# A change to a kernel

A Trainium2 kernel in raw Bass. Each change is traced through the code before it is run; then its result is given, and at the end why.

## The inputs

From the reference program:

~~~python
D_MODEL = 1024
BATCH = 1
SEQ = 256
DEPTH = 2
N_A_LAYERS = DEPTH // 2
N_B_LAYERS = DEPTH - N_A_LAYERS
POOL_WINDOWS = (2, 4, 8, 16)
N_POOL_GROUPS = len(POOL_WINDOWS)
POOL_GROUP = D_MODEL // N_POOL_GROUPS
HEAD_DIM = 64
N_HEADS = D_MODEL // HEAD_DIM
MOBA_BLOCK = 256
MOBA_TOPK = 3
Q_BLOCK = 128
NUM_BUCKETS = 32
MAX_DISTANCE = 128
D_FF = -(-8 * D_MODEL // (3 * 256)) * 256
EPS = 1e-6
DEPTH_2 = 1
F32 = jnp.float32
RMS_EPS = 1e-6
N_ATTN_HEADS = 8
ATTN_HEAD_DIM = 64
ATTN_W = N_ATTN_HEADS * ATTN_HEAD_DIM
IDX_HEADS = 16
IDX_DIM = 32
IDX_Q = IDX_HEADS * IDX_DIM
TOPK_MAX = 256
Q_BLOCK_2 = 64
N_BUCKETS = 32
RWKV_HEADS = 8
RWKV_HEAD = 64
RWKV_W = RWKV_HEADS * RWKV_HEAD
DECAY_LORA = 64
ICLR_LORA = 64
GATE_LORA = 128
RWKV_IN = 3 * RWKV_W + DECAY_LORA + ICLR_LORA + GATE_LORA
GN_EPS = 64e-5
RWKV_START = 3 * ATTN_W + IDX_Q + IDX_DIM + IDX_HEADS
N_IN = RWKV_START + RWKV_IN + 2 * D_MODEL
N_EXPERTS = 64
N_GROUPS = 8
TOPK_GROUPS = 4
MOE_TOPK = 8
def setup_inputs(seed=0):
    out = dict(first_inputs(seed))
    for name, value in second_inputs(seed + 1).items():
        if name != "x":
            out[name + "_2"] = value
    return out
def setup_inputs(seed=0):
    import zlib
    import numpy as np
    out = dict(_drawn_inputs(seed))
    spreads = {}
    factors = {'norm1_g_2': 2.681,
     'k_k_2': 47.576,
     'k_a_2': 4.667,
     'lnx_g_2': 30.829,
     'lnx_b_2': 23.595,
     'final_g_2': 7.565,
     'norm2_g_2': 4.289}
    for name, (base, spread) in spreads.items():
        noise = np.random.default_rng([zlib.crc32(name.encode()), seed]).standard_normal(out[name].shape)
        drawn = base * np.exp(spread * noise) if base else spread * noise
        out[name] = jnp.asarray(drawn.astype(out[name].dtype))
    for name, factor in factors.items():
        out[name] = (out[name] * factor).astype(out[name].dtype)
    return out
~~~

## The kernel

This version passes the check below. Parts that the changes do not touch are left out, as marked.

~~~python
import math
from contextlib import ExitStack
import numpy as np
import concourse.bass as bass
from concourse import mybir
F32 = mybir.dt.float32
BF16 = mybir.dt.bfloat16
F32R = mybir.dt.float32r
I32 = mybir.dt.int32
ALU = mybir.AluOpType
ACT = mybir.ActivationFunctionType
AX_X = mybir.AxisListType.X
P = 128
T = 256
TB = T // P
D = 1024
KC = D // P
D_FF = 2816
FFN_CHUNKS = D_FF // P
# ... lines 20 to 29 left out
EXPERTS, GROUPS, TOP_GROUPS, MOE_TOPK, EXPERT_FF = 64, 8, 4, 8, 256
ROUTED_SCALE = 2.5
# ... lines 32 to 34 left out
TAKEN = -3e38
TILE = KC * P
SLOT = 3 * TILE
RING = 11
S_FFN1 = 0
S_KVQ = S_FFN1 + FFN_CHUNKS
S_ADA = S_KVQ + 8
S_O = S_ADA + 16
S_FFN2 = S_O + 3
# ... lines 44 to 54 left out
CAP = 64
PAIRS = EXPERTS // 2
QUADS = EXPERTS // 4
# ... lines 58 to 64 left out
VEC = {}
_n = 0
for _name, _w in VEC_PARTS:
    VEC[_name] = (_n, _n + _w)
    _n += _w
N_VEC = _n
# ... lines 71 to 87 left out
    two = lambda m: np.concatenate([m, m], 0)
# ... lines 89 to 115 left out
def build(nc, xT, vec, consts, selector, inv_count, pool_w, ws, rel, lora, router, router_bias, experts, out):
    bias_line = nc.dram_tensor("bias_line", (HEADS_1 + HEADS_2, SHIFTS, 2 * T), F32, kind="Internal").ap()
    dense_rows = nc.dram_tensor("dense_rows", (EXPERTS, T), F32, kind="Internal").ap()
    with ExitStack() as ctx:
        def sb(name, shape, dt=F32):
            return ctx.enter_context(nc.sbuf_tensor(name, shape, dt))
        def sem(name):
            return ctx.enter_context(nc.semaphore(name))
        ring_at = -(-nc.sbuf_base // 32) * 32
        ring = sb("ring", [P, RING * SLOT])
        scr_at = -(-nc.sbuf_base // 32) * 32
        scr = sb("scr", [P, 14600])
        x = sb("x", [P, KC, T])
        vecs = sb("vecs", [P, N_VEC])
        con = sb("con", [P, N_CONST])
        ones = sb("ones", [P, P])
        zeros = sb("zeros", [P, 512], BF16)
        rt = sb("rt", [P, T])
        rinv = sb("rinv", [P, T])
        small = sb("small", [P, 64])
        mod = sb("mod", [P, 48])
        scale1 = sb("scale1", [P, KC])
        scale2 = sb("scale2", [P, KC])
        relw = sb("relw", [BUCKETS + 1, HEADS_1 + HEADS_2])
        banks = ctx.enter_context(nc.psum_tensor("banks", [P, 8, 512], F32))
        B = [banks[:, i, :] for i in range(8)]
        def view(lo, *dims, base=scr):
            n = int(np.prod(dims))
            v = base[:, lo:lo + n]
            if len(dims) == 2:
                return v.rearrange("p (a b) -> p a b", a=dims[0])
            if len(dims) == 3:
                return v.rearrange("p (a b c) -> p a b c", a=dims[0], b=dims[1])
            return v
        def rounded(name, at, cols):
            return nc.alloc_sbuf_tensor_at(name, [P, cols], F32R, offset=at)[:]
        def slot(n):
            return ring[:, PLACE[n] * SLOT:(PLACE[n] + 1) * SLOT]
        def vcol(name, c):
            return vecs[:, VEC[name][0] + c:VEC[name][0] + c + 1]
# ... lines 156 to 158 left out
        headones = cst("headones")
        eps, gn_eps = small[:, 0:1], small[:, 1:2]
        h = view(0, KC, T)
        sq = view(2048, KC, T)
        hp, pw_b, pw_c = view(4352, KC, PAD + T), view(6528, KC, PAD + T), view(8704, KC, PAD + T)
# ... lines 164 to 170 stand in the diff
        act_lo = [rounded(f"act_lo{q}", scr_at + 4 * (4096 + T * q), T) for q in range(1)] + [rounded("act_lo1", scr_at + 4 * 5632, T)]
        slot_lo = [rounded(f"slot_lo{q}", ring_at + 4 * SLOT * q, SLOT) for q in range(RING)]
        hq = sq
        ex, pts = view(2048, 3, 384), view(3200, 2, 384)
        nmax, rsum, rrec = small[:, 2:8], small[:, 8:14], small[:, 14:20]
        q1, k1, v1, bias1 = view(4352, KC, T), view(6400, KC, T), view(8448, TB, D), view(10496, HEADS_1, T)
# ... lines 177 to 183 stand in the diff
        csil, csig = small[:, 20:28], small[:, 28:36]
        modrow = view(12032, 3, 512)
        line_sb, sel_sb = view(13952, 2 * T), view(0, 2 * T)
        q2, k2, v2, iqT = view(2048, AC, T), view(3072, AC, T), view(4096, TB, ATTN_W), view(5120, AC, T)
        ikr, iw = view(6144, T), view(6400, TB, IDX_HEADS)
        zr = view(6432, ZR, T + 1)
        sig_a, sig_r = view(10032, KC, T), view(12080, KC, T)
        o2, rw = view(0, AC, T), view(1024, AC, T)
        in_hi = slot_lo[4][:, 0:KC * T].rearrange("p (c t) -> p c t", c=KC)
        in_lo = kv_lo
        win_hi = [rounded(f"win_hi{q}", scr_at + 4 * (10032 + TILE * q), TILE) for q in range(4)]
        v2_cols = rounded("v2_hi", scr_at + 4 * 10032, 4 * TILE)
        v2_hi = v2_cols.rearrange("p (t c m) -> p t c m", t=4, c=KC)
        v2_lo_cols = rounded("v2_lo", ring_at + 4 * (SLOT * PLACE[S_WIN + 6] + 2 * TILE), 4 * TILE)
# ... lines 198 to 238 left out
        gathered_h = [view(7506 + 2048 * q, KC, 4 * CAP) for q in range(2)]
        pick = [rounded(f"pick{q}", scr_at + 4 * (11608 + 512 * q), TB * 4 * CAP).rearrange("p (a b) -> p a b", a=TB) for q in range(2)]
        spread = [rounded(f"spread{q}", scr_at + 4 * (13656 + T * q), T) for q in range(2)]
        ident_r = rounded("ident_r", scr_at + 4 * 14168, P)
        gate_hi, gate_lo = (rounded(n, scr_at + 4 * at, TB * EXPERTS).rearrange("p (a e) -> p a e", a=TB) for n, at in (("gate_hi", 14296), ("gate_lo", 14424)))
        slot_gate = [small[:, 56 + q:57 + q] for q in range(2)]
        sig_p, gated_p, act_p, act_pt = view(4352, T), view(4608, T), view(4864, T), view(5120, 2, P)
        out_hi = rounded("out_hi", scr_at + 4 * 5376, D)
        out_lo = rounded("out_lo", scr_at + 4 * 12632, D)
        sig_s, act_s = view(6432, T), view(6688, T)
        wb = view(5 * SLOT, UNITS, T, base=ring)
        weighted = view(9216, 2, T)
        landed = [sem(f"weights_landed{i}") for i in range(RING)]
        w_used = sem("weights_used")
        x_loaded, vec_loaded, const_loaded, sel_loaded, pool_loaded = (sem(s) for s in ("x_loaded", "vec_loaded", "const_loaded", "sel_loaded", "pool_loaded"))
# ... lines 254 to 260 stand in the diff
        csig_ready, csil_ready, mod_copied, mod_turned, mod_ready = (
            sem(s) for s in ("csig_ready", "csil_ready", "mod_copied", "mod_turned", "mod_ready"))
        out_ready, out_done = sem("out_ready"), sem("out_done")
        bias2_lora_loaded, router_loaded = sem("bias2_lora_loaded"), sem("router_loaded")
        idx_ready, relu_ready, relu_used = sem("idx_ready"), sem("relu_ready"), sem("relu_used")
        iw_turned, iw_ready = sem("iw_turned"), sem("iw_ready")
        shifted, lora_in, lora_out, decay_ready, iclr_ready = (
            sem(n) for n in ("shifted", "lora_in", "lora_out", "decay_ready", "iclr_ready"))
        kk_sq, kk_norm, bonus_in, bonus_used, head_sums_ready = (sem(n) for n in ("kk_sq", "kk_norm", "bonus_in", "bonus_used", "head_sums_ready"))
        tilde_ready, turned, turned_used = (sem(n) for n in ("tilde_ready", "turned", "turned_used"))
        pair_ready, pair_used, level_m, level_x, x_copied, level_d, inv_ready = (
            sem(n) for n in ("pair_ready", "pair_used", "level_m", "level_x", "x_copied", "level_d", "inv_ready"))
        rhs_ready, rhs_copied, u_ready, u_copied, g_ready, state_ready, y_ready, y_copied = (
            sem(n) for n in ("rhs_ready", "rhs_copied", "u_ready", "u_copied", "g_ready", "state_ready", "y_ready", "y_copied"))
        gn_sq, gn_rt, rw_ready = (sem(n) for n in ("gn_sq", "gn_rt", "rw_ready"))
        KK_SUM, BONUS_SUM, GN_SUM, GN_VAR = 1, 2, 3, 4
        br_ready, mixed_ready = sem("br_ready"), sem("mixed_ready")
        logits_ready, scores_ready, gates_ready, gates_turned, gates_copied, gates_stored = (
            sem(n) for n in ("logits_ready", "scores_ready", "gates_ready", "gates_turned", "gates_copied", "gates_stored"))
        shared_landed, shared_gated, tok_turned, tok_hi_ready, tok_lo_ready = (sem(n) for n in ("shared_landed", "shared_gated", "tok_turned", "tok_hi_ready", "tok_lo_ready"))
        mask_ready, rank_ready, beyond_ready, beyond_sum, flag_ready = (sem(n) for n in ("mask_ready", "rank_ready", "beyond_ready", "beyond_sum", "flag_ready"))
        gu_landed, down_landed = [sem(f"gu_landed{u}") for u in range(UNITS)], [sem(f"down_landed{u}") for u in range(UNITS)]
        pick_turned, spread_ready = sem("pick_turned"), sem("spread_ready")
        pick_ready, gather_ready, gather_copied = sem("pick_ready"), sem("gather_ready"), sem("gather_copied")
        pair_gu, pair_sig, pair_act, pair_turned, pair_act_t, pair_down, pair_hi, pair_lo, pair_spread = (
            sem(n) for n in ("pair_gu", "pair_sig", "pair_act", "pair_turned", "pair_act_t", "pair_down", "pair_hi", "pair_lo", "pair_spread"))
        unit_landed, wb_landed = [sem(f"unit_landed{u}") for u in range(UNITS)], [sem(f"wb_landed{u}") for u in range(UNITS)]
        unit_used, dense_gu, dense_sig, dense_step, dense_act = (sem(n) for n in ("unit_used", "dense_gu", "dense_sig", "dense_step", "dense_act"))
        h_hi_ready, h_lo_ready = sem("h_hi_ready"), sem("h_lo_ready")
        kvq_w_hi, kvq_w_lo, win_w_hi, win_w_lo = (sem(n) for n in ("kvq_weights_hi", "kvq_weights_lo", "win_weights_hi", "win_weights_lo"))
        gu_hi_ready, gu_lo_ready, down_hi_ready, down_lo_ready = (sem(n) for n in ("gu_hi_ready", "gu_lo_ready", "down_hi_ready", "down_lo_ready"))
        dve_step, act_step = sem("dve_step"), sem("act_step")
        block = ctx.enter_context(nc.Block())
        LHALF = NCH * AC // 2
        def level_bank(b0, half, col):
            return banks[:, b0 + 2 * half:b0 + 2 * half + 2, col:col + LHALF // 2 * CH].rearrange("p a (j t) -> p a j t", t=CH)
        def level_half(a, half):
            return a[:, half * LHALF:(half + 1) * LHALF, :].rearrange("p (j a) t -> p a j t", a=2)
        def four_heads(b0):
# ... lines 300 to 309 stand in the diff
        BR_GROUP = 48
        W_IW, W_IK, W_ZR, W_V, W_Q, W_GATE = 0, 5, 6, 20, 24, 32
        def win_hi_of(i):
            if W_V <= i < W_Q:
                return v2_cols[:, (i - W_V) * TILE:(i - W_V + 1) * TILE]
# ... lines 315 to 325 left out
        def load_toeplitz(eng, dst, first, heads, signal):
            for a in range(P // SHIFTS):
                start = first * SHIFTS * 2 * T + P - 1 - SHIFTS * a
                src = bass.AP(bias_line.tensor, start, [[2 * T - 1, SHIFTS], [SHIFTS * 2 * T, heads], [1, T]])
                eng.dma_start(dst[SHIFTS * a:SHIFTS * (a + 1)], src).then_inc(signal, 16)
        @block.sync
        def _(sp):
# ... lines 333 to 335 left out
            sp.dma_start(vecs[:], vec).then_inc(vec_loaded, 16)
# ... lines 337 to 340 left out
            for n in range(RING):
                if n == 2:
                    sp.wait_ge(line_copied, 1)
                    heads = HEADS_1 + HEADS_2
                    sp.dma_start(bias_line, line_sb[0:heads, :].unsqueeze(1).broadcast_to([heads, SHIFTS, 2 * T])).then_inc(line_stored, 16)
                    sp.dma_start(con[:], consts).then_inc(const_loaded, 16)
                load(n)
            with sp.Fori(1, S_TURNS // RING) as i:
                for s in range(RING):
                    sp.wait_ge(w_used, RING * i + (s + 1 - RING))
                    sp.dma_start(slot(s), ws[RING * i + s]).then_inc(landed[s], 16)
# ... lines 352 to 426 left out
        def _(pe):
            def wait_slot(n):
                pe.wait_ge(landed[PLACE[n]], 16 * LOADS[n])
            def norm_sum(k):
                for g in range(4):
                    pe.wait_ge(sq_ready, 4 * k + g + 1)
                    for c in (2 * g, 2 * g + 1):
                        mm = nc.tensor.matmul(B[6][:, 0:T], ones[:], sq[:, c, :], start=(c == 0), stop=(c == KC - 1))
                mm.then_inc(ss_ready, 1)
# ... lines 436 to 451 left out
            def ffn(base, k, done):
                clear_y()
                with pe.Fori(0, 2) as i:
                    for s in range(RING + 1):
                        if s < RING:
                            w, lo, bank = gu_hi[s % 2], slot_lo[PLACE[base + s]], B[4 + s % 2]
                            pe.wait_ge(gu_lo_ready, RING * i + (done + s + 1))
                            for half in range(2):
                                for c in range(KC):
                                    part = slice(half * TILE + c * P, half * TILE + (c + 1) * P)
                                    if s == 0 and half == 0:
                                        pe.wait_ge(h_lo_ready, H_PARTS[k] + c + 1)
                                    mm = three(bank[:, half * T:(half + 1) * T], w[:, part], lo[:, part], h_hi[:, c, :], h_lo[:, c, :], c == 0, c == KC - 1)
                            mm.then_inc(gu_ready, 1)
                        if s >= 1:
                            a = (s - 1) % 2
                            w, lo = down_hi[a], slot_lo[PLACE[base + s - 1]][:, 2 * TILE:]
                            pe.wait_ge(act_ready, RING * i + (done + s))
                            pe.wait_ge(down_lo_ready, RING * i + (done + s))
                            for c in range(KC):
                                part = slice(c * P, (c + 1) * P)
                                mm = three(B[c // 2][:, c % 2 * T:c % 2 * T + T], w[:, part], lo[:, part], act_hi[a], act_lo[a], False, False)
                            mm.then_inc(w_used, 1)
# ... lines 475 to 526 left out
            def proj_three(u, stationary, moving, ready=None, n=T):
# ... lines 528 to 530 left out
                for c in range(KC):
                    if ready is not None:
                        pe.wait_ge(h_lo_ready, ready + c + 1)
# ... lines 534 to 552 left out
            pe.wait_ge(csil_ready, 1)
            attention(HEADS_1, 0, q1, k1, v1, ex, pts, B[4:5], between=modulation)
            pe.wait_ge(o_copied, HEADS_1 // 2)
            for i in range(24, 32):
# ... lines 557 to 559 left out
                for c in range(KC):
                    mm = nc.tensor.matmul(B[dc // 2][:, dc % 2 * T:dc % 2 * T + T], w[:, c * P:(c + 1) * P], h[:, c, :], start=(c == 0), stop=(c == KC - 1))
                if dc % 2:
                    mm.then_inc(res_ready, 1)
            pe.wait_ge(res_ready, 4)
# ... lines 565 to 577 stand in the diff
            def head_sums(src, b0):
                for c in range(AC):
                    mm = nc.tensor.matmul(B[b0 + c // 2][:, c % 2 * T:c % 2 * T + T], headones, src[:, c, :], start=True, stop=True)
                return mm
            def low_rank(b0, lo, src, col):
                for c in range(AC):
                    mm = nc.tensor.matmul(B[b0 + c // 2][:, c % 2 * T:c % 2 * T + T], loraw[lo, col + c * P:col + (c + 1) * P], lo_t[lo, src, :], start=True, stop=True)
# ... lines 585 to 687 left out
            def products(b0, lhs, rhs, start, stop):
# ... lines 689 to 794 left out
            done = 2 * FFN_CHUNKS
# ... lines 796 to 800 left out
            def two_quads(i, n=None):
                first, last = n == 0, n == QUADS // 2 - 1
                shared_gu, shared_down = SHARED_GATE_UP.get(n, {}), SHARED_DOWN.get(n, {})
                for k in range(4):
# ... lines 805 to 818 left out
                    if more:
                        pe.wait_ge(pick_ready, 2 * i + (q + 2))
                        if k - 1 in shared_gu:
                            pe.wait_ge(act_ready, done + shared_gu[k - 1] + 1)
# ... lines 823 to 845 left out
                    if k in shared_down:
                        pe.wait_ge(act_ready, done + shared_down[k] + 1)
# ... lines 848 to 865 left out
                            mm = expert_down(unit((s - 1) // 2), (s - 1) % 2, act_f[:, (s - 1) % 2, :])
                            if s % 2 == 0:
                                mm.then_inc(unit_used, 1)
            norm_sum(7)
        @block.scalar
# ... lines 871 to 877 stand in the diff
                    if k == 0:
# ... lines 879 to 884 stand in the diff
                if k in (1, 3, 6):
                    load_table(ACT.Sigmoid)
# ... lines 887 to 907 stand in the diff
            def evacuate(u, dst, n=T, func=ACT.Copy):
                act.wait_ge(proj_ready, u + 1)
                nc.scalar.activation(dst, PROJ_BANKS[u % 3][:, 0:n], func).then_inc(proj_used, 1)
            def attention(heads, n0, oT, ex, pts, o_banks):
                for j in range(heads + 3):
# ... lines 913 to 917 left out
                    if 2 <= j <= heads + 1:
# ... lines 919 to 922 left out
                        nc.scalar.activation(pts[:, a % 2, :], B[2 + a % 2][:, 0:384], ACT.Copy).then_inc(pts_ready, 1)
                    if j >= 3 and j % 2 == 0:
                        a = (j - 3) // 2
                        act.wait_ge(o_ready, n0 + 2 * a + 2)
                        nc.scalar.activation(oT[:, a, :], o_banks[a % len(o_banks)][:, 0:T], ACT.Copy).then_inc(o_copied, 1)
            act.wait_ge(ones_ready, 1)
            load_table(ACT.Sqrt)
            act.wait_ge(line_ready, 1)
            nc.scalar.activation(line_sb[0:HEADS_1 + HEADS_2, :], B[7][0:HEADS_1 + HEADS_2, :], ACT.Copy).then_inc(line_copied, 1)
# ... lines 932 to 941 stand in the diff
                        act.wait_ge(landed[PLACE[S_KVQ + n // 3]], 16 * LOADS[S_KVQ + n // 3])
                lo = SLOT * PLACE[S_KVQ] + t0 * TILE
                nc.scalar.activation(dst, ring[:, lo:lo + nt * TILE], ACT.Copy).then_inc(kvq_w_hi, 1)
            first_parts(v_hi[0], 0, 2)
            norm_squares(2)
            for c in range(0, KC, 2):
                act.wait_ge(h_ready, H_BASE[2] + c + 2)
                nc.scalar.activation(kv_hi[:, c:c + 2, :], h[:, c:c + 2, :], ACT.Copy).then_inc(h_hi_ready, 1)
# ... lines 950 to 952 left out
            for g in range(V_PAIRS):
# ... lines 954 to 957 left out
                if g == V_PAIRS - 2:
                    keys_queries_parts(0)
                    keys_queries_parts(1)
                    act.wait_ge(h_ready, H_BASE[2] + 2 * KC)
                    for c in range(0, KC, 2):
                        nc.scalar.activation(hq_hi[:, c:c + 2, :], hq[:, c:c + 2, :], ACT.Copy).then_inc(h_hi_ready, 1)
            for n in range(KQ_TILES):
                if n + 2 < KQ_TILES:
                    keys_queries_parts(n + 2)
                evacuate(U_K1 + n, k1[:, n, :] if n < KC else q1[:, n - KC, :])
            attention(HEADS_1, 0, h, ex, pts, B[4:5])
            act.wait_ge(w_used, S_O)
# ... lines 970 to 978 stand in the diff
                nc.scalar.activation(dst, slot(n)[:, lo:hi], ACT.Copy).then_inc(win_w_hi, 1)
            def tile_part(i):
                first_part(win_hi_of(i), S_WIN + i // 3, i % 3 * TILE, (i % 3 + 1) * TILE)
            for i in range(3):
                tile_part(i)
            norm_squares(5)
            for c in range(0, KC, 2):
                act.wait_ge(h_ready, H_BASE[5] + c + 2)
                nc.scalar.activation(in_hi[:, c:c + 2, :], h[:, c:c + 2, :], ACT.Copy).then_inc(h_hi_ready, 1)
# ... lines 988 to 1001 left out
            for i, d in enumerate(dsts):
# ... lines 1003 to 1006 left out
                if i == LO_AT:
                    act.wait_ge(shifted, 2)
                    nc.scalar.activation(lo_t[0:64, 0, :], lo_t[0:64, 0, :], ACT.Tanh).then_inc(lora_in, 1)
                    nc.scalar.activation(lo_t[:, 1, :], lo_t[:, 1, :], ACT.Sigmoid).then_inc(lora_in, 1)
                if i == DECAY_AT:
                    act.wait_ge(lora_out, 1)
                    for c in range(AC):
                        nc.scalar.activation(b1[:, c, :], B[c // 2][:, c % 2 * T:c % 2 * T + T], ACT.Sigmoid, bias=vcol("decay_w0", c)).then_inc(act_step, 1)
# ... lines 1015 to 1019 left out
                    nc.scalar.activation(b1, b1, ACT.Exp, scale=-math.exp(-0.5)).then_inc(decay_ready, 1)
# ... lines 1021 to 1086 left out
            nc.scalar.activation(dense_t[0:EXPERTS, :], B[5][0:EXPERTS, 0:T], ACT.Copy).then_inc(gates_copied, 1)
            def copy_gathered(q, step, bank):
                nc.scalar.activation(gathered_h[q % 2][:, 2 * step:2 * step + 2, :], bank.rearrange("p (c s) -> p c s", c=2), ACT.Copy).then_inc(gather_copied, 1)
            for step in range(4):
                act.wait_ge(gather_ready, step + 1)
                copy_gathered(0, step, B[4 + step])
            def two_quads(i, n=None):
                first, last = n == 0, n == QUADS // 2 - 1
                shared_gu = SHARED_GATE_UP.get(n, {})
                for k in range(4):
                    q, more = k // 2, not (last and k >= 2)
                    act.wait_ge(pair_gu, 4 * i + (k + 1))
                    nc.scalar.activation(sig_p, B[4][:, 0:T], ACT.Sigmoid).then_inc(pair_sig, 1)
                    act.wait_ge(pick_turned, 4 * i + (k + 1))
                    nc.scalar.activation(spread[k % 2], B[6][:, 0:T], ACT.Copy)
                    for j in range(2):
                        ins = nc.scalar.activation(slot_gate[k % 2][CAP * j:CAP * (j + 1), :], B[6][CAP * j:CAP * (j + 1), T + j:T + j + 1], ACT.Copy)
                    ins.then_inc(spread_ready, 1)
# ... lines 1105 to 1108 left out
                    nc.scalar.activation(act_pt, B[7][:, 0:2 * P].rearrange("p (f s) -> p f s", f=2), ACT.Copy).then_inc(pair_act_t, 1)
# ... lines 1110 to 1112 left out
                    for half in range(2):
                        act.wait_ge(pair_down, 8 * i + (2 * k + half + 1))
                        nc.scalar.activation(out_hi[:, half * 512:(half + 1) * 512], B[6 + half], ACT.Copy).then_inc(pair_hi, 1)
                    if k in shared_gu:
                        act.wait_ge(gu_ready, 2 * FFN_CHUNKS + shared_gu[k] + 1)
                        nc.scalar.activation(sig_s, B[5][:, 0:T], ACT.Sigmoid).then_inc(sig_ready, 1)
# ... lines 1119 to 1125 left out
            with act.If(overflow > 0):
                with act.Fori(0, EXPERTS // UNITS) as i:
                    for s in range(2 * UNITS):
                        act.wait_ge(dense_gu, 2 * UNITS * i + (s + 1))
                        nc.scalar.activation(sig_f[:, s % 2, :], B[4 + s % 2][:, 0:T], ACT.Sigmoid).then_inc(dense_sig, 1)
            norm_squares(7)
        @block.vector
        def _(dve):
            steps = [0]
            def then(ins):
                steps[0] += 1
                ins.then_inc(dve_step, 1)
                dve.wait_ge(dve_step, steps[0])
            def norm_scale(k, weight, dst):
                dve.wait_ge(rt_ready, k + 1)
# ... lines 1141 to 1182 stand in the diff
                for b in range(4):
                    xb = x[:, 2 * b:2 * b + 2, :]
                    nc.vector.tensor_tensor(xb, B[b].rearrange("p (a t) -> p a t", a=2), xb, ALU.add).then_inc(x_ready, 1)
            def attention(heads, n0, bias, extra, ex):
                for j in range(heads + 1):
                    if j < heads:
# ... lines 1189 to 1192 left out
                        nc.vector.scalar_tensor_tensor(e[:, 0:T], b[:, 0:T], HEAD ** -0.5, bias[:, j, :], ALU.mult, ALU.add)
                        m = nc.vector.scalar_tensor_tensor(e[:, T:T + P], b[:, T:T + P], HEAD ** -0.5, bias[:, j, P:T], ALU.mult, ALU.add)
                        m.then_inc(s_used, 1)
                        dve.wait_ge(s_used, n0 + j + 1)
                        if extra is not None:
                            then(nc.vector.tensor_tensor(e, e, extra, ALU.add))
                        nc.vector.tensor_reduce(nmax[:, k:k + 1], e[:, 0:T], AX_X, ALU.max, negate=True)
                        nc.vector.tensor_reduce(nmax[:, k + 1:k + 2], e[:, T:T + P], AX_X, ALU.max, negate=True).then_inc(max_ready, 1)
                    if j >= 1:
                        a = j - 1
                        e, k = ex[:, a % 3, :], 2 * (a % 3)
                        dve.wait_ge(exp_ready, n0 + a + 1)
# ... lines 1205 to 1215 stand in the diff
            then(nc.vector.memset(gn_eps, GN_EPS))
            nc.vector.memset(hp[:, :, 0:PAD], 0.0).then_inc(ones_ready, 1)
            dve.wait_ge(vec_loaded, 16)
            norm_scale(0, lambda c: vcol("norm_mixer0", c), lambda c: hp[:, c, PAD:])
            dve.wait_ge(h_ready, KC)
            W = PAD + T
            then(nc.vector.tensor_tensor(pw_b[:, :, 1:W], hp[:, :, 1:W], hp[:, :, 0:W - 1], ALU.add))
            then(nc.vector.tensor_tensor(pw_c[:, 2:, 3:W], pw_b[:, 2:, 3:W], pw_b[:, 2:, 1:W - 2], ALU.add))
            then(nc.vector.tensor_tensor(pw_b[:, 4:, 7:W], pw_c[:, 4:, 7:W], pw_c[:, 4:, 3:W - 4], ALU.add))
            then(nc.vector.tensor_tensor(pw_c[:, 6:, 15:W], pw_b[:, 6:, 15:W], pw_b[:, 6:, 7:W - 8], ALU.add))
            dve.wait_ge(pool_loaded, 32)
            for g in range(4):
                win = (pw_b, pw_c)[g % 2][:, 2 * g:2 * g + 2, PAD:]
# ... lines 1229 to 1243 stand in the diff
                nc.vector.tensor_tensor(dst, ring[:, lo:lo + dst.shape[-1]], hi.bitcast(F32), ALU.subtract).then_inc(kvq_w_lo, 1)
            def value_parts(g):
                second_part(g, v_lo[g], v_hi[g % 2], 2 * TILE * g)
# ... lines 1247 to 1253 stand in the diff
                if c < KC:
                    for n in (c, c + 1):
                        nc.vector.scalar_tensor_tensor(h[:, n, :], x[:, n, :], vcol("kv_norm", n), rinv[:], ALU.mult, ALU.mult).then_inc(h_ready, 1)
                if c >= 4:
                    n = c - 4
                    dve.wait_ge(h_hi_ready, (KV_PARTS + n) // 2 + 1)
                    nc.vector.tensor_tensor(kv_lo[:, n:n + 2, :], h[:, n:n + 2, :], kv_hi[:, n:n + 2, :].bitcast(F32), ALU.subtract).then_inc(h_lo_ready, 2)
            value_parts(1)
            for c in range(KC):
                nc.vector.scalar_tensor_tensor(hq[:, c, :], x[:, c, :], vcol("norm_mixer1", c), rinv[:], ALU.mult, ALU.mult).then_inc(h_ready, 1)
            value_parts(2)
            value_parts(3)
            keys_queries_parts(0)
            keys_queries_parts(1)
            for c in range(0, KC, 2):
                dve.wait_ge(h_hi_ready, (HQ_PARTS + c) // 2 + 1)
                nc.vector.tensor_tensor(hq_lo[:, c:c + 2, :], hq[:, c:c + 2, :], hq_hi[:, c:c + 2, :].bitcast(F32), ALU.subtract).then_inc(h_lo_ready, 2)
            for n in range(2, KQ_TILES):
# ... lines 1272 to 1289 stand in the diff
                last = nc.vector.scalar_tensor_tensor(x[:, c, :], x[:, c, :], vcol("final_norm", c), rinv[:], ALU.mult, ALU.mult)
                if c % 2:
                    last.then_inc(x_ready, 1)
            def norm_modulated(k, scale, shift, parts=None):
                dve.wait_ge(rt_ready, k + 1)
                then(nc.vector.reciprocal(rinv[:], rt[:]))
                for c in range(KC + 1):
                    if c < KC:
                        nc.vector.scalar_tensor_tensor(h[:, c, :], x[:, c, :], scale[:, c:c + 1], rinv[:], ALU.mult, ALU.mult).then_inc(dve_step, 1)
                    if c:
                        dve.wait_ge(dve_step, steps[0] + c)
                        nc.vector.tensor_scalar(h[:, c - 1, :], h[:, c - 1, :], mod[:, shift + c - 1:shift + c], None, ALU.add).then_inc(h_ready, 1)
                    if parts is not None and c >= 4 and c % 2 == 0:
                        parts(c - 4)
                steps[0] += KC
            def input_parts(c):
                dve.wait_ge(h_hi_ready, (IN_PARTS + c) // 2 + 1)
                nc.vector.tensor_tensor(in_lo[:, c:c + 2, :], h[:, c:c + 2, :], in_hi[:, c:c + 2, :].bitcast(F32), ALU.subtract).then_inc(h_lo_ready, 2)
# ... lines 1308 to 1318 left out
            def shift_mixed(lo, hi):
                for c in range(lo, hi):
                    nc.vector.scalar_tensor_tensor(zs[:, c, :], zs[:, c, :], vcol("tshift_mu", c), zr[:, c, 1:], ALU.mult, ALU.add).then_inc(shifted, 1)
# ... lines 1322 to 1335 left out
            def top_keys(rounds):
                for it in range(rounds):
                    for qb in range(2):
                        last = nc.vector.max(top8[:, qb, :], work[:, parts[qb]])
                    then(last)
                    for qb in range(2):
                        last = nc.vector.match_replace(work[:, parts[qb]], top8[:, qb, :], work[:, parts[qb]], TAKEN)
# ... lines 1343 to 1351 left out
            def per_chunk(fn):
                for c in range(AC):
                    last = fn(c)
# ... lines 1355 to 1362 left out
            for c in range(AC):
                last = nc.vector.tensor_scalar(b2[:, c, :], b3[:, c, :], vcol("r_k", c), None, ALU.mult)
# ... lines 1365 to 1399 left out
            nc.vector.tensor_tensor(inv, pair_bank(0), every("first"), ALU.mult).then_inc(pair_used, 1)
# ... lines 1401 to 1460 left out
            def gated_residual(first, sem_of, gate):
                for b in range(4):
                    dve.wait_ge(sem_of, first + 2 * b + 2) if first is not None else None
                    for c in (2 * b, 2 * b + 1):
                        last = nc.vector.scalar_tensor_tensor(x[:, c, :], B[b][:, c % 2 * T:c % 2 * T + T], mod[:, gate + c:gate + c + 1], x[:, c, :], ALU.mult, ALU.add)
# ... lines 1466 to 1473 left out
            for tb in range(TB):
                for g in range(GROUPS):
                    last = nc.vector.max(grp8[:, tb, g, :], choice[:, tb, g * 8:(g + 1) * 8])
            then(last)
            then(nc.vector.tensor_tensor(gsum, grp8[:, :, :, 0], grp8[:, :, :, 1], ALU.add))
            for tb in range(TB):
                last = nc.vector.max(gwork[:, tb, :], gsum[:, tb, :])
            then(last)
            then(nc.vector.tensor_copy(gtop[:, :, 0:TOP_GROUPS], gwork[:, :, 0:TOP_GROUPS]))
            for tb in range(TB):
                last = nc.vector.match_replace(gwork[:, tb, :], gtop[:, tb, :], gsum[:, tb, :], TAKEN)
# ... lines 1485 to 1488 left out
            for tb in range(TB):
                last = nc.vector.max(gtop[:, tb, :], choice[:, tb, :])
            then(last)
            for tb in range(TB):
                last = nc.vector.match_replace(cwork[:, tb, :], gtop[:, tb, :], choice[:, tb, :], TAKEN)
# ... lines 1494 to 1499 left out
            for tb in range(TB):
                last = nc.vector.tensor_scalar(sel_e[:, tb, :], sel_e[:, tb, :], den[:, tb:tb + 1], ROUTED_SCALE, ALU.mult, ALU.mult)
# ... lines 1502 to 1511 left out
            def build_pick(buf, e):
                by_token = rank_e[:, :, e] if isinstance(e, slice) else rank_e[:, :, bass.ds(e, 4)]
                slots = cst("slots").unsqueeze(1).unsqueeze(1).broadcast_to([P, TB, 4, CAP])
                dst = pick[buf].rearrange("p a (e s) -> p a e s", e=4)
# ... lines 1516 to 1522 left out
            base = steps[0]
            def two_quads(i, n=None):
                first, last = n == 0, n == QUADS // 2 - 1
                shared_gu = SHARED_GATE_UP.get(n, {})
                for k in range(4):
# ... lines 1528 to 1537 left out
                    for half in range(2):
                        dve.wait_ge(pair_hi, 8 * i + (2 * k + half + 1))
                        part = (slice(None), slice(half * 512, (half + 1) * 512))
                        ins = nc.vector.tensor_tensor(out_lo[part], B[6 + half], out_hi[part].bitcast(F32), ALU.subtract)
# ... lines 1542 to 1555 left out
            with dve.If(overflow > 0):
                with dve.Fori(0, EXPERTS // UNITS) as i:
                    for s in range(2 * UNITS):
                        gu = B[4 + s % 2]
# ... lines 1560 to 1571 left out
            for c in range(KC):
                last = nc.vector.scalar_tensor_tensor(x[:, c, :], x[:, c, :], vcol("final_g", c), rinv[:], ALU.mult, ALU.mult)
# ... lines 1574 to 1591 left out
def columns(v):
    return np.asarray(v).reshape(-1, P).T
def layout(i):
    i = {k: np.asarray(v) for k, v in i.items()}
    vecs = {"norm_mixer0": i["norm_mixer"][0], "norm_mixer1": i["norm_mixer"][1], "norm_ffn0": i["norm_ffn"][0],
# ... lines 1597 to 1619 left out
    gu = np.concatenate([gate.reshape(n, KC, P, EXPERT_FF), up.reshape(n, KC, P, EXPERT_FF)], 3).transpose(0, 2, 1, 3).reshape(n, P, KC * 2 * EXPERT_FF)
# ... lines 1621 to 1645 left out
~~~

## The check

Each version is built for the chip and then run in the instruction-level simulator with its race detector on. The run must end, and the outputs must be finite and agree with the reference within bounds. A version can fail by a data race, a semaphore race, a deadlock, NaN or inf, wrong values, a read of memory that it has not written, or a refusal by the build. The simulator fills memory that was never written with NaN and refuses most reads of bytes that still belong to an earlier tile.

## Change 1, to the kernel above

~~~diff
--- before.py
+++ after.py
@@ -164,7 +164,8 @@
         icnt, poolw = view(10880, 4, T), view(11904, 4, 2, T)
         sig_f, gated, act_f = view(4352, 2, T), view(4864, 2, T), view(5376, 2, T)
         h_hi = rounded("h_hi", scr_at + 4 * 5888, KC * T).rearrange("p (c t) -> p c t", c=KC)
-        h_lo = rounded("h_lo", scr_at + 4 * 2048, KC * T).rearrange("p (c t) -> p c t", c=KC)
+        h_lo = rounded("h_lo", scr_at, KC * T).rearrange("p (c t) -> p c t", c=KC)
+        up_r = view(2048, T)
         gu_hi = [rounded(f"gu_hi{q}", scr_at + 4 * (7936 + 2 * TILE * q), 2 * TILE) for q in range(2)]
         down_hi = [rounded(f"down_hi{q}", scr_at + 4 * (12032 + TILE * q), TILE) for q in range(2)]
         act_hi = [rounded(f"act_hi{q}", scr_at + 4 * (14080 + T * q), T) for q in range(2)]
@@ -177,7 +178,7 @@
         kv_hi = rounded("kv_hi", scr_at + 4 * 4352, KC * T).rearrange("p (c t) -> p c t", c=KC)
         kv_lo = rounded("kv_lo", scr_at, KC * T).rearrange("p (c t) -> p c t", c=KC)
         hq_hi = slot_lo[PLACE[S_KVQ + 1]][:, 0:KC * T].rearrange("p (c t) -> p c t", c=KC)
-        hq_lo = h_lo
+        hq_lo = rounded("hq_lo", scr_at + 4 * 2048, KC * T).rearrange("p (c t) -> p c t", c=KC)
         v_hi = [rounded(f"v_hi{q}", scr_at + 4 * at, 2 * TILE) for q, at in enumerate((6400, 10496))]
         v_lo = [rounded(f"v_lo{g}", ring_at + 4 * (SLOT * PLACE[S_KVQ] + 2 * TILE * g), 2 * TILE) for g in range(KC // 2)]
         kq_hi = [slot_lo[PLACE[S_KVQ]][:, q * TILE:(q + 1) * TILE] for q in range(3)]
@@ -254,7 +255,7 @@
         sq_ready, ss_ready, rt_ready, h_ready, x_ready = (sem(s) for s in ("sq_ready", "ss_ready", "rt_ready", "h_ready", "x_ready"))
         ones_ready, line_ready, line_copied, line_stored, bias_loaded = (sem(s) for s in ("ones_ready", "line_ready", "line_copied", "line_stored", "bias_loaded"))
         pool_d, pool_y = sem("pool_d"), sem("pool_y")
-        gu_ready, sig_ready, act_ready = sem("gu_ready"), sem("sig_ready"), sem("act_ready")
+        gu_ready, gr_ready, sig_ready, act_ready = (sem(s) for s in ("gu_ready", "gr_ready", "sig_ready", "act_ready"))
         proj_ready, proj_used, res_ready = sem("proj_ready"), sem("proj_used"), sem("res_ready")
         s_ready, s_used, max_ready, exp_ready, p_ready, pt_ready, pts_ready, o_ready, o_copied = (
             sem(s) for s in ("s_ready", "s_used", "max_ready", "exp_ready", "p_ready", "pt_ready", "pts_ready", "o_ready", "o_copied"))
@@ -300,10 +301,12 @@
             return banks[:, b0:b0 + 2, 0:2 * CH].rearrange("p a (b t) -> p a b t", t=CH)
         def by_bank(a):
             return a.rearrange("p (a b) t -> p a b t", a=2)
-        H_BASE = [0, 8, 16, 32, 40, 40, 48, 56]
+        H_BASE = {2: 8, 5: 24, 6: 32}
         H_PARTS = {1: 0, 3: 3 * KC}
         KV_PARTS, HQ_PARTS, IN_PARTS = KC, 2 * KC, 4 * KC
         O2_PARTS, RW_PARTS, MIXED_PARTS = 5 * KC, 5 * KC + AC, 6 * KC
+        def mod_products(q):
+            return B[4 + q % 2][:, 16 * (q // 2):16 * (q // 2) + 12]
         PROJ_BANKS = [B[4], B[5], B[7]]
         U_V1, U_K1, U_Q1 = 0, 8, 16
         U_Z = 24
@@ -565,13 +568,14 @@
             pe.sem_inc(w_used, 3)
             pe.wait_ge(mod_copied, 4)
             for q in range(4):
+                if q == 2:
+                    norm_sum(3)
                 for j in range(3):
                     for t in range(4):
                         row = slice(32 * q, 32 * q + 1)
-                        mm = nc.tensor.matmul(B[4 + q][:, 4 * j + t:4 * j + t + 1], modrow[row, j, t * P:(t + 1) * P], ones[row, 0:1], start=True, stop=True)
+                        mm = nc.tensor.matmul(mod_products(q)[:, 4 * j + t:4 * j + t + 1], modrow[row, j, t * P:(t + 1) * P], ones[row, 0:1], start=True, stop=True)
             mm.then_inc(mod_turned, 1)
             pe.wait_ge(mod_ready, 1)
-            norm_sum(3)
             ffn(S_FFN2, 3, FFN_CHUNKS)
             norm_sum(4)
             norm_sum(5)
@@ -871,7 +875,7 @@
         def _(act):
             def load_table(func):
                 nc.scalar.activation(small[:, 60:61], eps, func)
-            def norm_squares(k):
+            def norm_squares(k, weight=None):
                 if k:
                     load_table(ACT.Sqrt)
                 for g in range(4):
@@ -879,6 +883,9 @@
                         act.wait_ge(x_loaded, 16)
                     else:
                         act.wait_ge(x_ready, 4 * (k - 1) + g + 1)
+                    if weight is not None:
+                        nc.scalar.activation(h_hi[:, 2 * g, :], x[:, 2 * g, :], ACT.Copy, scale=vcol(weight, 2 * g))
+                        nc.scalar.activation(h_hi[:, 2 * g + 1, :], x[:, 2 * g + 1, :], ACT.Copy, scale=vcol(weight, 2 * g + 1)).then_inc(h_hi_ready, 1)
                     nc.scalar.activation(sq[:, 2 * g:2 * g + 2, :], x[:, 2 * g:2 * g + 2, :], ACT.Square).then_inc(sq_ready, 1)
                 act.wait_ge(ss_ready, k + 1)
                 nc.scalar.activation(rt[:], B[6][:, 0:T], ACT.Sqrt, scale=1.0 / D, bias=eps).then_inc(rt_ready, 1)
@@ -887,21 +894,18 @@
             def ffn_start(base):
                 act.wait_ge(landed[PLACE[base]], 16 * LOADS[base])
                 nc.scalar.activation(gu_hi[0], slot(base)[:, 0:2 * TILE], ACT.Copy).then_inc(gu_hi_ready, 1)
-            def ffn(base, k, done):
+            def ffn(base, done):
                 def first_part(dst, s, lo, hi, signal):
                     nc.scalar.activation(dst, slot(base + s)[:, lo:hi], ACT.Copy).then_inc(signal, 1)
                 def split_gate_up(s, i):
                     act.wait_ge(landed[PLACE[base + s]], 16 * i + 16 * LOADS[base + s])
                     first_part(gu_hi[s % 2], s, 0, 2 * TILE, gu_hi_ready)
-                for c in range(0, KC, 2):
-                    act.wait_ge(h_ready, H_BASE[k] + c + 2)
-                    nc.scalar.activation(h_hi[:, c:c + 2, :], h[:, c:c + 2, :], ACT.Copy).then_inc(h_hi_ready, 1)
                 with act.Fori(0, 2) as i:
                     for s in range(RING):
                         if s + 1 < RING:
                             split_gate_up(s + 1, i)
-                        act.wait_ge(gu_ready, RING * i + (done + s + 1))
-                        nc.scalar.activation(sig_f[:, s % 2, :], B[4 + s % 2][:, 0:T], ACT.Sigmoid).then_inc(sig_ready, 1)
+                        act.wait_ge(gr_ready, RING * i + (done + s + 1))
+                        nc.scalar.activation(sig_f[:, s % 2, :], gated[:, s % 2, :], ACT.Sigmoid).then_inc(sig_ready, 1)
                         first_part(down_hi[s % 2], s, 2 * TILE, SLOT, down_hi_ready)
                     with act.If(i < 1):
                         split_gate_up(0, 1)
@@ -932,10 +936,10 @@
             norm_squares(0)
             act.wait_ge(pool_d, 4)
             ffn_start(S_FFN1)
-            norm_squares(1)
+            norm_squares(1, "norm_ffn0")
             act.wait_ge(vec_loaded, 16)
             nc.scalar.activation(csig, vecs[:, VEC["c"][0]:VEC["c"][1]], ACT.Sigmoid).then_inc(csig_ready, 1)
-            ffn(S_FFN1, 1, 0)
+            ffn(S_FFN1, 0)
             def first_parts(dst, t0, nt):
                 for n in range(t0, t0 + nt):
                     if n % 3 == 0:
@@ -970,9 +974,9 @@
             for q in range(4):
                 nc.scalar.activation(modrow[32 * q:32 * q + 1, :, :], banks[32 * q:32 * q + 1, 5:8, :], ACT.Copy).then_inc(mod_copied, 1)
             ffn_start(S_FFN2)
-            norm_squares(3)
+            norm_squares(3, "norm_ffn1")
             act.wait_ge(mod_turned, 1)
-            ffn(S_FFN2, 3, FFN_CHUNKS)
+            ffn(S_FFN2, FFN_CHUNKS)
             norm_squares(4)
             def first_part(dst, n, lo, hi):
                 act.wait_ge(landed[PLACE[n]], 16 * LOADS[n])
@@ -1141,42 +1145,48 @@
                 then(nc.vector.reciprocal(rinv[:], rt[:]))
                 for c in range(KC):
                     nc.vector.scalar_tensor_tensor(dst(c), x[:, c, :], weight(c), rinv[:], ALU.mult, ALU.mult).then_inc(h_ready, 1)
-            def ffn(base, done, k, weight, meanwhile=None):
+            def ffn(base, done, k, weight, residual_pair, h_free, columns=None, meanwhile=None):
                 def second_part(hi, s, lo, to, signal):
                     nc.vector.tensor_tensor(slot_lo[PLACE[base + s]][:, lo:to], slot(base + s)[:, lo:to], hi.bitcast(F32), ALU.subtract).then_inc(signal, 1)
                 def split_gate_up(s, i):
                     dve.wait_ge(gu_hi_ready, RING * i + (done + s + 1))
                     second_part(gu_hi[s % 2], s, 0, 2 * TILE, gu_lo_ready)
-                split_gate_up(0, 0)
+                for b in range(5):
+                    if b < 4:
+                        residual_pair(b)
+                    if b == 1:
+                        split_gate_up(0, 0)
+                        h_free()
+                    if b:
+                        dve.wait_ge(h_hi_ready, H_PARTS[k] // 2 + b)
+                        for c in (2 * b - 2, 2 * b - 1):
+                            nc.vector.scalar_tensor_tensor(h_lo[:, c, :], x[:, c, :], vcol(weight, c), h_hi[:, c, :].bitcast(F32), ALU.mult, ALU.subtract).then_inc(h_lo_ready, 1)
                 dve.wait_ge(rt_ready, k + 1)
                 then(nc.vector.reciprocal(rinv[:], rt[:]))
-                for c in range(0, KC + 4, 2):
-                    if c < KC:
-                        for n in (c, c + 1):
-                            nc.vector.scalar_tensor_tensor(h[:, n, :], x[:, n, :], weight(n), rinv[:], ALU.mult, ALU.mult).then_inc(h_ready, 1)
-                    if c >= 4:
-                        n = c - 4
-                        dve.wait_ge(h_hi_ready, (H_PARTS[k] + n) // 2 + 1)
-                        nc.vector.tensor_tensor(h_lo[:, n:n + 2, :], h[:, n:n + 2, :], h_hi[:, n:n + 2, :].bitcast(F32), ALU.subtract).then_inc(h_lo_ready, 2)
+                if columns is not None:
+                    columns()
                 act_raw = act_f[:, 0, :]
                 with dve.Fori(0, 2) as i:
                     for s in range(RING):
                         if s + 1 < RING:
                             split_gate_up(s + 1, i)
-                        dve.wait_ge(sig_ready, RING * i + (done + s + 1))
                         gu, a = B[4 + s % 2], s % 2
                         def step(n, ins):
                             ins.then_inc(dve_step, 1)
-                            dve.wait_ge(dve_step, 3 * RING * i + (steps[0] + 3 * s + n + 1))
-                        step(0, nc.vector.tensor_tensor(gated[:, a, :], gu[:, 0:T], sig_f[:, a, :], ALU.mult))
-                        step(1, nc.vector.tensor_tensor(act_raw, gated[:, a, :], gu[:, T:2 * T], ALU.mult))
-                        step(2, nc.vector.tensor_copy(act_hi[a], act_raw))
+                            dve.wait_ge(dve_step, 4 * RING * i + (steps[0] + 4 * s + n + 1))
+                        dve.wait_ge(gu_ready, RING * i + (done + s + 1))
+                        nc.vector.tensor_tensor(gated[:, a, :], gu[:, 0:T], rinv[:], ALU.mult).then_inc(gr_ready, 1)
+                        nc.vector.tensor_tensor(up_r, gu[:, T:2 * T], rinv[:], ALU.mult).then_inc(dve_step, 1)
+                        dve.wait_ge(sig_ready, RING * i + (done + s + 1))
+                        step(1, nc.vector.tensor_tensor(gated[:, a, :], gated[:, a, :], sig_f[:, a, :], ALU.mult))
+                        step(2, nc.vector.tensor_tensor(act_raw, gated[:, a, :], up_r, ALU.mult))
+                        step(3, nc.vector.tensor_copy(act_hi[a], act_raw))
                         nc.vector.tensor_tensor(act_lo[a], act_raw, act_hi[a].bitcast(F32), ALU.subtract).then_inc(act_ready, 1)
                         dve.wait_ge(down_hi_ready, RING * i + (done + s + 1))
                         second_part(down_hi[a], s, 2 * TILE, SLOT, down_lo_ready)
                     with dve.If(i < 1):
                         split_gate_up(0, 1)
-                steps[0] += 3 * FFN_CHUNKS
+                steps[0] += 4 * FFN_CHUNKS
                 if meanwhile is not None:
                     meanwhile()
                 dve.wait_ge(w_used, base + FFN_CHUNKS)
@@ -1205,11 +1215,10 @@
                         then(nc.vector.reciprocal(rrec[:, k:k + 2], rsum[:, k:k + 2]))
                         nc.vector.tensor_scalar(e[:, 0:T], e[:, 0:T], rrec[:, k:k + 1], None, ALU.mult)
                         nc.vector.tensor_scalar(e[:, T:T + P], e[:, T:T + P], rrec[:, k + 1:k + 2], None, ALU.mult).then_inc(p_ready, 1)
-            def residual(first):
-                for b in range(4):
-                    dve.wait_ge(res_ready, first + b + 1)
-                    xb = x[:, 2 * b:2 * b + 2, :]
-                    nc.vector.tensor_tensor(xb, B[b].rearrange("p (a t) -> p a t", a=2), xb, ALU.add).then_inc(x_ready, 1)
+            def attention_residual(b):
+                dve.wait_ge(res_ready, b + 1)
+                xb = x[:, 2 * b:2 * b + 2, :]
+                nc.vector.tensor_tensor(xb, B[b].rearrange("p (a t) -> p a t", a=2), xb, ALU.add).then_inc(x_ready, 1)
             nc.vector.memset(ones[:], 1.0)
             nc.vector.memset(zeros[:], 0.0)
             nc.vector.memset(eps, EPS)
@@ -1229,15 +1238,12 @@
                 hg = h[:, 2 * g:2 * g + 2, :]
                 then(nc.vector.tensor_tensor(hg, win, icnt[:, g:g + 1, :].broadcast_to([P, 2, T]), ALU.mult))
                 nc.vector.tensor_tensor(hg, hg, hp[:, 2 * g:2 * g + 2, PAD:], ALU.subtract).then_inc(pool_d, 1)
-            for g in range(4):
+            def pool_residual(g):
                 dve.wait_ge(pool_y, g + 1)
                 for e in range(2):
                     c = 2 * g + e
                     last = nc.vector.scalar_tensor_tensor(x[:, c, :], B[g][:, e * T:(e + 1) * T], vcol("pool_scale", c), x[:, c, :], ALU.mult, ALU.add)
                 last.then_inc(x_ready, 1)
-            dve.wait_ge(csig_ready, 1)
-            nc.vector.tensor_tensor(csil, csig, vecs[:, VEC["c"][0]:VEC["c"][1]], ALU.mult).then_inc(csil_ready, 1)
-            dve.wait_ge(line_stored, 16)
             def second_part(n, dst, hi, at):
                 dve.wait_ge(kvq_w_hi, n + 1)
                 lo = SLOT * PLACE[S_KVQ] + at
@@ -1247,7 +1253,9 @@
             def keys_queries_parts(n):
                 i = KC + n
                 second_part(V_PAIRS + n, slot_lo[PLACE[S_KVQ + i // 3]][:, i % 3 * TILE:(i % 3 + 1) * TILE], kq_hi[n % 3], i * TILE)
-            ffn(S_FFN1, 0, 1, lambda c: vcol("norm_ffn0", c), meanwhile=lambda: value_parts(0))
+            ffn(S_FFN1, 0, 1, "norm_ffn0", pool_residual, lambda: dve.wait_ge(line_stored, 16), meanwhile=lambda: value_parts(0))
+            dve.wait_ge(csig_ready, 1)
+            nc.vector.tensor_tensor(csil, csig, vecs[:, VEC["c"][0]:VEC["c"][1]], ALU.mult).then_inc(csil_ready, 1)
             dve.wait_ge(rt_ready, 3)
             then(nc.vector.reciprocal(rinv[:], rt[:]))
             for c in range(0, KC + 4, 2):
@@ -1272,18 +1280,17 @@
                 keys_queries_parts(n)
             dve.wait_ge(bias_loaded, 16 * P // SHIFTS)
             attention(HEADS_1, 0, bias1, None, ex)
-            residual(0)
-            dve.wait_ge(mod_turned, 1)
-            by_row = lambda a: a.rearrange("p (j q t) -> p j q t", j=3, q=4)
-            for q in range(4):
-                products = B[4 + q][:, 0:12].rearrange("p (j t) -> p j t", j=3)
-                ins = nc.vector.tensor_tensor(by_row(mod[:])[:, :, q, :], products, by_row(vecs[:, VEC["ada_b"][0]:VEC["ada_b"][1]])[:, :, q, :], ALU.add)
-            ins.then_inc(mod_ready, 1)
-            dve.wait_ge(mod_ready, 1)
-            for dst, col, g in ((scale1, 8, "norm1_g"), (scale2, 32, "norm2_g")):
-                last = nc.vector.scalar_tensor_tensor(dst[:], mod[:, col:col + 8], 1.0, vecs[:, VEC[g][0]:VEC[g][1]], ALU.add, ALU.mult)
-            then(last)
-            ffn(S_FFN2, FFN_CHUNKS, 3, lambda c: vcol("norm_ffn1", c))
+            def modulation_columns():
+                dve.wait_ge(mod_turned, 1)
+                by_row = lambda a: a.rearrange("p (j q t) -> p j q t", j=3, q=4)
+                for q in range(4):
+                    ins = nc.vector.tensor_tensor(by_row(mod[:])[:, :, q, :], mod_products(q).rearrange("p (j t) -> p j t", j=3), by_row(vecs[:, VEC["ada_b"][0]:VEC["ada_b"][1]])[:, :, q, :], ALU.add)
+                ins.then_inc(mod_ready, 1)
+                dve.wait_ge(mod_ready, 1)
+                for dst, col, g in ((scale1, 8, "norm1_g"), (scale2, 32, "norm2_g")):
+                    last = nc.vector.scalar_tensor_tensor(dst[:], mod[:, col:col + 8], 1.0, vecs[:, VEC[g][0]:VEC[g][1]], ALU.add, ALU.mult)
+                then(last)
+            ffn(S_FFN2, FFN_CHUNKS, 3, "norm_ffn1", attention_residual, lambda: dve.wait_ge(res_ready, 4), modulation_columns)
             dve.wait_ge(rt_ready, 5)
             then(nc.vector.reciprocal(rinv[:], rt[:]))
             for c in range(KC):
~~~

### Trace

1. The diff, in order.
 - `h_lo` moves from scr 2048 to scr 0, `up_r` is new at 2048..2304, and `hq_lo` gets its own allocation at 2048.
 - `gr_ready` is a new semaphore.
 - `H_BASE` becomes `{2: 8, 5: 24, 6: 32}`, and `mod_products` uses B4/B5 columns 0..12 and 16..28.
 - PE: `norm_sum(3)` moves between the products of q=1 and q=2.
 - ACT: `norm_squares` may write `h_hi` as x times the weight. `ffn` drops its `h_hi` copies, waits on `gr_ready` and takes Sigmoid of `gated`.
 - DVE: `ffn` interleaves the residual with `h_lo`, multiplies by `rinv` after the matmul, and uses four `dve_step` counts per chunk.
 - The residuals become functions, the csil product moves after FFN1, and the modulation sums move into `columns`.

2. Scratch map in float columns, TILE=1024: h/`h_lo` 0..2048, sq 2048..4096, `act_lo0` 4096..4352, `sig_f` 4352..4864, `gated` 4864..5376, `act_f` 5376..5888, `h_hi` 5888..7936, `gu_hi` 7936..12032, `down_hi` 12032..14080, `act_hi` 14080..14592. Nothing new overlaps inside the FFN loop except `up_r` with sq chunk 0. PE reads sq in `norm_sum`; DVE passes `rt_ready` first, which follows `ss_ready`, hence the last sq read. The next ACT write to sq waits for `x_ready` from after the loop.

3. FFN1, early `h_hi` writes. Do they hit live pool data (hp 4352..6528, pw_b 6528..8704)? ACT passes `act.wait_ge(pool_d, 4)` before `ffn_start`, and the last `pool_d` follows all DVE reads of hp and pw. The weight column is read before ACT's own `vec_loaded` wait, but `x_ready` comes from DVE after `dve.wait_ge(vec_loaded, 16)`. Ordered transitively.

4. FFN1, `h_lo` over h while PE still multiplies pool groups. At b=1 the wait has reached `pool_y` 2 and chunks 0,1 (group 0) are written; at b=2 `pool_y` is 3 and chunks 2,3 go; at b=4 `pool_y` is 4 and chunks 6,7 go. With `poolw` shaped (4, 2, T), each group uses its own two chunks. The PE pool lines are left out, but DVE's `B[g]` read rests on the same `pool_y`. sel_sb at 0..512 was already overwritten by hg.

5. `line_stored` has moved. line_sb is 13952..14464. `down_hi[1]` (13056..14080) and `act_hi` touch it. ACT writes `down_hi` only after `gr_ready`, which DVE raises after `h_free()`. poolw (11904..13952) meets `gu_hi[1]` up to 12032: ACT writes that after `norm_squares(1)`, which needs `x_ready` 4, hence `pool_y` 4.

6. FFN2, the same regions. h holds attention output read by the output projection; `h_lo` is written after `dve.wait_ge(res_ready, 4)`, raised by the last projection. `h_hi` overlaps q1 and k1, whose PE reads precede `res_ready` and so `x_ready`. modrow (12032..13568) is overwritten by `down_hi` only after ACT's `mod_turned` wait.

7. Counts. `x_ready` before FFN1 is 0, before FFN2 is 4+4=8, and `norm_squares(3)` waits 4*2+g+1. `h_hi_ready`: FFN1 gives 4, kv 4, hq 4, so FFN2 starts at 12 and DVE waits 24//2+b, matching. `h_lo_ready`: 8+8+8=24, then single increments against `H_PARTS[3] + c + 1`. `h_ready`: norm 0 gives 8, norm 2 runs 8 to 24, norm 5 runs 24 to 32, norm 6 starts at 32; the final_norm step raises none. `H_BASE` agrees.

8. RAW of x in `h_lo`: `scalar_tensor_tensor(h_lo..., x...)` at b reads chunks the residual wrote at b-1. `h_hi_ready` at +b follows ACT's `x_ready` wait for that group, so DVE has the write completed. `h_hi`'s first half carries no increment, but ScalarE is strict FIFO and the second half signals.

9. Loop, i=0 s=0, done=0. DVE: `split_gate_up(1,0)` waits `gu_hi_ready` 2, raised by ACT before its `gr_ready` wait. Then `gu_ready` 1, `gated` with `gr_ready` 1, `up_r` with dve_step +1. ACT writes `sig_f`; DVE waits `sig_ready` 1. `step(1)` waits base+2, which needs both `up_r` and itself; `step(2)` waits +3, `step(3)` +4. The next base is 4*1. Is the in-place `gated` write racing ACT's read? `sig_ready` is raised by that reading instruction. Middle, i=0 s=5: base 20, waits 22, 23, 24. Last, i=1 s=10: 44+40+4=88, equal to 4*22 added to `steps[0]`.

10. Buffer reuse now that ACT no longer waits `gu_ready`. `gr_ready` n implies `gu_ready` n. `gu_hi[(s+1)%2]` is rewritten after `gr_ready` s, so PE finished chunk s-1. `down_hi[s%2]` is rewritten after `gr_ready` s+1; PE issued down(s-2) before gu(s), and the Trainium skill's TensorE page states that matmuls complete in program order. `act_hi` is covered by DVE's `gu_ready` wait. At the trip boundary chunks 10 and 11 share B4 and parity 0: PE waits `gu_lo_ready` 12, raised by `split_gate_up(0, 1)` after DVE's chunk 10 reads, including `up_r`, completed. Down(10) precedes gu(11) on PE, so `act_hi[0]` and `down_hi[0]` are free.

11. PSUM around the modulation. PE waits `mod_copied` 4 before B5..B7 are reused. `norm_sum(3)` writes B6; ACT reads it while PE writes q=2,3 into B4/B5, now separate banks. DVE reads those after `mod_turned`, and PE waits `mod_ready` before gu writes B4. `start=True` at q=2 clears bits, not q=0's data, in disjoint columns. A sharper question: q=0 and q=2 come from row tiles 0 and 64 into B4, and the Trainium skill's PSUM page warns that different row tiles in one bank and quadrant can collide when concurrent. Between them stand q=1's twelve matmuls and eight full-array, 256-column matmuls of `norm_sum(3)`, which use every row group, so by in-order completion q=0's are not in flight with q=2's. The same separation holds for q=1 and q=3 in B5.

12. Cycles. DVE residuals wait on `res_ready`, and those of pairs 2 and 3 also stand behind `h_hi_ready` waits, which need only the `x_ready` of earlier pairs; `split_gate_up(0, 0)` needs `ffn_start`, placed before `norm_squares(3)`; PE's `norm_sum(3)` needs sq, which needs `x_ready`. `rt_ready` 4 needs no modulation product of q=2 or q=3. `columns()` then waits `mod_turned`, and PE waits `mod_ready` last. `clear_y` follows `norm_sum`, which needs all four residual reads. csil after FFN1 feeds PE's `csil_ready` wait only at attention. No cycle.

13. Values. `rinv` comes from a ones matmul, so it is the same on all partitions and varies with token; scaling gate and up by it after the product is exact algebra. Sigmoid gets the scaled gate, and gate*sigmoid*up is restored. `h_hi` plus `h_lo` still splits x times weight. `rinv` is not rewritten during the loop.

14. Legality. Scale as a [P,1] operand is a ScalarE operand form, and Copy is in every table set. DVE reads one PSUM input per instruction, and `h_lo` is written as F32R. One semaphore is added.

15. Weighing: no open fault. The riskiest new accesses are `h_lo` over h, closed by `pool_y` and `res_ready` 4, and the shared B4/B5 products, closed by the intervening `norm_sum(3)`. The small residue is that row-tile rule and the Copy with an operand scale. The forecast is a pass.

Verdict before the run: it passes the check (chance of passing: 86 in 100).

### Result

The version failed with a data race.

~~~text
PsumBankConflict: PSUM bank conflict (core 0): PE WRITE(banks) and the earlier PE WRITE(banks) both use PSUM bank 4, partitions 0-31, and nothing orders them: the earlier instruction is PE instruction #2489 and engine PE is only synchronized with PE instructions through #2477. PSUM collision: two Tensor Engine matmuls from different row tiles (stationary operands at SBUF partitions 0 and 64, tiling mode 32x128) write the same PSUM bank quadrant (partitions 0-127 and 0-127) without ordering. The PE array runs different row tiles of one tiling mode concurrently; on trn2 this is NRT error 1004 (PSUM_COLLISION) at 4 or more fp32 columns per matmul and silently wrong sums at 1-2 columns.
Prior Instruction I-2567 :  PE Matmult out=[dt.float32@banks_set+2059:[[4096, 128], [1, 1]]] in=[dt.float32@ones_set:[[128, 1], [1, 1]], dt.float32@scr_set+13440:[[14600, 1], [1, 128]]] start_tensor_calc=True stop_tensor_calc=True tile_size=(32, 128) tile_position=(0, 0) 
Current Instruction I-2592 :  PE Matmult out=[dt.float32@banks_set+2064:[[4096, 128], [1, 1]]] in=[dt.float32@ones_set+8192:[[128, 1], [1, 1]], dt.float32@scr_set+946432:[[14600, 1], [1, 128]]] start_tensor_calc=True stop_tensor_calc=True tile_size=(32, 128) tile_position=(64, 0) 
~~~

## Trying a fix

The message names two PE writes to bank 4: column 11 (2059 - 2048), the last of the twelve q=0 products, row tile 0, and column 16, the first q=2 product, row tile 64. `mod_products` set this off by giving q=0 and q=2 one bank; formerly each q had its own. PE instruction #2489 ends those twelve, so #2477 stands just before them. Step 11 took the matmuls in between as separation, but `norm_sum(3)` waits only for `sq_ready`, which follows no q=0 completion. PE has to wait for its own completion before q=2. `norm_sum(3)` raises `ss_ready` to 4 on its last matmul, issued after q=0 and q=1, and matmuls complete in program order. One wait on that also orders q=1 before q=3 in B5, and needs no new semaphore.

~~~diff
--- before.py
+++ after.py
@@ -571,4 +571,5 @@
                 if q == 2:
                     norm_sum(3)
+                    pe.wait_ge(ss_ready, 4)
                 for j in range(3):
                     for t in range(4):
~~~

The count is exact: norms 0 to 3 raise `ss_ready` once each, and the fifth increment comes later on PE, after the wait. The wait brings PE's known progress past all q=0 and q=1 products. It depends only on matmuls already issued, so it closes no cycle, and `mod_products` stays shared. The remaining risk is a second fault that this one hid in FFN2 or its modulation columns, or values out of bounds; both seem unlikely. Chance of passing: 88 in 100.

The patched version passed the check.

The pass confirms that the wait on `ss_ready` supplies the missing order, though the patched version was not run on a chip. The patch cures the fault and keeps the shared banks. The PE calls of `norm_sum(0)` to `norm_sum(2)` stand in left-out lines, so the count of 4 rests on them; ACT's printed wait for `ss_ready` at `k + 1` agrees with it. "PE has to wait for its own completion" is too strong: a separate bank for each row tile also meets the rule. The same wait covers q=1 and q=3 in B5, which no run tested alone.

## Why change 1 failed

The deciding rule is in the message and on the Trainium skill's PSUM page: different row tiles of one tiling mode may not write one bank and quadrant unordered. Before the change `B[4 + q]` gave each row tile its own bank, so these products needed no wait between them.

Chip harm is unclear (not run): one-column writes risk silently wrong sums, but eight full-array matmuls stand between.

The trace in hindsight. Step 11 went wrong. It found the exact pair and the warning, then closed it: "so by in-order completion q=0's are not in flight with q=2's". In-order completion says that q=0 finishes before later matmuls finish, not that it has finished before q=2 starts. That the full-array matmuls drain the earlier row tile was assumed.

The printed code showed the gap: the q=0 and q=1 products have no increment, and `mm.then_inc(mod_turned, 1)` follows only the last product. The `ss_ready` increment inside `norm_sum(3)` comes after both, but PE did not wait for it until the patched version. The PSUM page leaves synchronization between row tiles to software.

The same step excused q=1 and q=3 in B5, a second place with the same gap. Step 15 then called this a "small residue" and named the intervening `norm_sum(3)` as what closes it, though without a wait on its completion it does not, for the checker, order the two row tiles' writes. The recounted semaphore values in steps 7 and 9 hold.

To carry over. When a change puts outputs of matmuls from different row tiles of one tiling mode into one PSUM bank and quadrant, look for a completion wait or an explicit drain between the row tiles, or give each its own bank or quadrant; disjoint columns, program order and matmuls in between do not meet the checker's rule.
